# A change to a kernel

A Trainium2 kernel in Tile. Each change is traced through the code before it is run; then its result is given, and at the end why.

## The inputs

From the reference program:

~~~python
D_MODEL = 1024
BATCH = 1
SEQ = 512
DEPTH = 2
HEAD_DIM = 64
N_HEADS = D_MODEL // HEAD_DIM
BRANCH_WIDTH = N_HEADS * HEAD_DIM
N_MIXERS = 2
DILATED_PAIRS = ((128, 1), (512, 4), (2048, 16))
N_DIL_GROUPS = len(DILATED_PAIRS)
T5_BUCKETS = 32
T5_MAX_DISTANCE = 1024
GRID_W = 64
NA_ROWS = 8
NA_COLS = 16
NA_COL_BLOCK = 16
NA_SLAB = NA_COL_BLOCK + NA_COLS
RMS_EPS = 1e-6
NEG_INF = -1e30
N_A_LAYERS = (DEPTH + N_MIXERS - 1) // N_MIXERS
N_B_LAYERS = DEPTH // N_MIXERS
A_IN_COLS = N_DIL_GROUPS * 3 * BRANCH_WIDTH + BRANCH_WIDTH
B_IN_COLS = 4 * BRANCH_WIDTH
kernel_name = "hybrid_dilated_neighbourhood_encoder"
_drawn_inputs = setup_inputs
def setup_inputs(seed: int = 0) -> dict:
    key = jax.random.key(seed)
    ks = jax.random.split(key, 13)
    f32 = jnp.float32
    x = jax.random.normal(ks[0], (BATCH, SEQ, D_MODEL), f32)
    norm_gain = 1.0 + 0.02 * jax.random.normal(ks[1], (DEPTH, D_MODEL), f32)
    a_w_in = jax.random.normal(ks[2], (N_A_LAYERS, D_MODEL, A_IN_COLS), f32) * D_MODEL ** -0.5
    a_w_out = jax.random.normal(ks[3], (N_A_LAYERS, BRANCH_WIDTH, D_MODEL), f32) * BRANCH_WIDTH ** -0.5
    a_q_gain = 1.0 + 0.02 * jax.random.normal(ks[4], (N_A_LAYERS, N_DIL_GROUPS, HEAD_DIM), f32)
    a_k_gain = 1.0 + 0.02 * jax.random.normal(ks[5], (N_A_LAYERS, N_DIL_GROUPS, HEAD_DIM), f32)
    t5_bias = 0.1 * jax.random.normal(ks[6], (N_DIL_GROUPS * N_HEADS, T5_BUCKETS), f32)
    b_w_in = jax.random.normal(ks[7], (N_B_LAYERS, D_MODEL, B_IN_COLS), f32) * D_MODEL ** -0.5
    b_w_out = jax.random.normal(ks[8], (N_B_LAYERS, BRANCH_WIDTH, D_MODEL), f32) * BRANCH_WIDTH ** -0.5
    b_q_gain = 1.0 + 0.02 * jax.random.normal(ks[9], (N_B_LAYERS, HEAD_DIM), f32)
    b_k_gain = 1.0 + 0.02 * jax.random.normal(ks[10], (N_B_LAYERS, HEAD_DIM), f32)
    b_rpb = 0.1 * jax.random.normal(ks[11], (N_B_LAYERS, N_HEADS, 2 * NA_ROWS - 1, 2 * NA_COLS - 1), f32)
    return {"x": x, "norm_gain": norm_gain, "a_w_in": a_w_in, "a_w_out": a_w_out,
            "a_q_gain": a_q_gain, "a_k_gain": a_k_gain, "t5_bias": t5_bias,
            "b_w_in": b_w_in, "b_w_out": b_w_out, "b_q_gain": b_q_gain,
            "b_k_gain": b_k_gain, "b_rpb": b_rpb}
def setup_inputs(seed=0):
    import zlib
    import numpy as np
    out = dict(_drawn_inputs(seed))
    spreads = {}
    factors = {'norm_gain': 8.0,
     'a_q_gain': 8.0,
     'a_k_gain': 8.0,
     't5_bias': 8.0,
     'b_q_gain': 8.0,
     'b_k_gain': 8.0,
     'b_rpb': 7.248}
    for name, (base, spread) in spreads.items():
        noise = np.random.default_rng([zlib.crc32(name.encode()), seed]).standard_normal(out[name].shape)
        drawn = base * np.exp(spread * noise) if base else spread * noise
        out[name] = __import__('jax').numpy.asarray(drawn.astype(out[name].dtype))
    for name, factor in factors.items():
        out[name] = (out[name] * factor).astype(out[name].dtype)
    return out
~~~

## The kernel

This version passes the check below. Parts that the changes do not touch are left out, as marked.

~~~python
import math
from contextlib import ExitStack
from itertools import chain, cycle
import numpy as np
import concourse.bass as bass
import concourse.tile as tile
from concourse import mybir
from concourse.masks import make_identity
from concourse._compat import with_exitstack
F32 = mybir.dt.float32
F32R = mybir.dt.float32r
I32 = mybir.dt.int32
AF = mybir.ActivationFunctionType
ALU = mybir.AluOpType
AX = mybir.AxisListType
PSUM = bass.MemoryType.PSUM
DRAM = bass.MemoryType.DRAM
P = 128
S = 512
D = 1024
DH = 64
NHC = 8
KT = 8
EPS = 1e-6
SCALE = DH ** -0.5
BIG = 1e30
EXT = S + 64
A_HC = 1280 * KT
A_OUT = A_HC * NHC
B_IN = A_OUT + KT * D
B_HC = 512 * KT
B_OUT = B_IN + B_HC * NHC
W_COLS = B_OUT + KT * D
# ... lines 34 to 46 left out
):
    nc = tc.nc
    ctx.enter_context(tc.manual_schedule(engines={mybir.EngineType.PE}))
    cp = ctx.enter_context(tc.tile_pool(name="cp", bufs=1))
    big = ctx.enter_context(tc.tile_pool(name="big", bufs=1))
    wp = ctx.enter_context(tc.tile_pool(name="wp", bufs=3))
    wk = ctx.enter_context(tc.tile_pool(name="wk", bufs=2))
    ps_acc = ctx.enter_context(tc.tile_pool(name="ps_acc", bufs=4, space=PSUM))
    ps_log = ctx.enter_context(tc.tile_pool(name="ps_log", bufs=2, space=PSUM))
    ps_tp = ctx.enter_context(tc.tile_pool(name="ps_tp", bufs=1, space=PSUM))
    ps_o = ctx.enter_context(tc.tile_pool(name="ps_o", bufs=1, space=PSUM))
    dr = ctx.enter_context(tc.tile_pool(name="dr", bufs=1, space=DRAM))
    def sb(t, off, dims):
        return bass.AP(t.tensor, t.offset + off, [t.ap[0]] + dims)
    mid_rc = lambda t: sb(t, 64, [[128, 3], [1, 8], [8, 16]])
    edge_rc = lambda t: sb(t, 0, [[448, 2], [1, 8], [8, 8]])
    mid_q = lambda t: sb(t, 0, [[128, 3], [16, 8], [1, 16]])
    edge_q = lambda t: sb(t, 384, [[64, 2], [8, 8], [1, 8]])
    mid_o = lambda t: sb(t, 64, [[128, 3], [16, 8], [1, 16]])
    edge_o = lambda t: sb(t, 0, [[448, 2], [8, 8], [1, 8]])
    mid_cr = lambda t: sb(t, 64, [[128, 3], [1, 16], [16, 8]])
    edge_cr = lambda t: sb(t, 0, [[448, 2], [1, 8], [8, 8]])
    mid_n = lambda t: sb(t, 64, [[128, 3], [8, 16], [1, 8]])
    edge_n = lambda t: sb(t, 0, [[448, 2], [8, 8], [1, 8]])
    ident = cp.tile([P, P], F32, name="ident")
    make_identity(nc, ident)
    xm_d = dr.tile([S, D], F32, name="xm_d")
    l0_d = dr.tile([16, 4, 400], F32, name="l0_d")
    l12_d = dr.tile([16, 512], F32, name="l12_d")
    r_d = dr.tile([EXT, 1], F32, name="r_d")
    lb_d = dr.tile([P, 376], F32, name="lb_d")
    gb_d = dr.tile([P, 248], F32, name="gb_d")
    vh = [cp.tile([P, 4, 192], F32R, name=f"vh{i}") for i in range(2)]
    vl = [cp.tile([P, 4, 192], F32R, name=f"vl{i}") for i in range(2)]
    v12 = [cp.tile([P, 2, 4, 192], F32, name=f"v12_{i}") for i in range(2)]
    for i in range(2):
        nc.gpsimd.memset(vh[i].bitcast(F32)[:, :, 64:128], 1.0)
        nc.gpsimd.memset(vl[i].bitcast(F32)[:, :, 64:128], 0.0)
        nc.gpsimd.memset(
            v12[i].rearrange("p a b c -> p (a b) c")[:, :, 64:128], 1.0
        )
    pt_edge = {
        0: cp.tile([P, 512], F32, name="p_first"),
        3: cp.tile([P, 512], F32, name="p_last"),
    }
    nc.gpsimd.memset(pt_edge[0][:, 0:64], 0.0)
    nc.gpsimd.memset(pt_edge[3][:, 448:512], 0.0)
    hn_h = big.tile([P, KT, EXT], F32R, name="hn_h")
    hn_l = big.tile([P, KT, EXT], F32R, name="hn_l")
    x_all = big.tile([P, 4, D], F32, tag="y", name="x_all")
    y_l = big.tile([P, KT, S], F32R, name="y_l")
    def rsqrt(eng, r, ss, n, scale):
        v = wk.tile([P, 24], F32, tag="nv", name="nv", bufs=1)
        a = wk.tile([P, 24], F32, tag="na", name="na")
        eng.tensor_scalar(v[:, :n], ss, scale, EPS, op0=ALU.mult, op1=ALU.add)
        eng.tensor_scalar(
            r.bitcast(I32), v[:, :n].bitcast(I32), -0.5, float(0x5F3759DF), op0=ALU.mult, op1=ALU.add
        )
        for _ in range(3):
# ... lines 106 to 114 left out
    def split(raw, n):
        h = wp.tile([P, 512], F32R, tag="wh", name="wh", bufs=4)[:, :n]
        l = wp.tile([P, 512], F32R, tag="wl", name="wl", bufs=4)[:, :n]
        nc.scalar.copy(h, raw)
        turn[0] += 1
        eng = nc.gpsimd if turn[0] * 2 % 5 < 2 else nc.vector
        eng.tensor_sub(l, raw, h.bitcast(F32))
        return h, l
    def order_a(hc):
        return "qkgc" if hc == 0 else "kcqg" if hc == NHC - 1 else "kcgq"
    def blocks():
        for hc in range(NHC):
            b = hc * A_HC
            block = {"k": (b + 896 * KT, 256), "c": (b + 384 * KT, 512), "g": (b + 1152 * KT, 128), "q": (b, 384)}
            yield from (block[i] for i in order_a(hc))
        yield A_OUT, D
        for hc in range(NHC):
            b = B_IN + hc * B_HC
            yield from ((b, 384), (b + 384 * KT, 128))
        yield B_OUT, D
    def loads():
        for off, n in blocks():
            if n == D:
                for k in (*range(KT - 1), *range(KT)):
                    yield w[:, off + k * D : off + (k + 1) * D], D, n
                for k in range(0, KT, 2):
                    o = w[:, off + k * D : off + (k + 2) * D].rearrange("p (k c) -> p k c", k=2)
                    yield o[:, :, 512:D], D, n
                continue
            per = 1024 // n if n != 384 else 2
            for k0 in range(0, KT, per):
                yield w[:, off + k0 * n : off + (k0 + per) * n], per * n, n
    behind = []
    def raws():
        queue = []
        for src, cols, n in loads():
            raw = wp.tile([P, 1024], F32, tag="wraw", name="wraw", bufs=3)
            dst = raw[:, :cols]
            if len(src.shape) == 3:
                dst = dst.rearrange("p (k c) -> p k c", k=2)
            nc.sync.dma_start(dst, src)
            if behind:
                behind.pop()()
            queue.append((raw, cols, n))
            if len(queue) > 2:
                yield queue.pop(0)
        yield from queue
    def splits():
        queue = []
        for raw, cols, n in raws():
            step = 512 if n != 384 else 384
            for c in range(0, cols, step):
                queue.append((*split(raw[:, c : c + step], step), min(n, step)))
                if len(queue) > 3:
                    yield queue.pop(0)
        yield from queue
    def steps():
        for h, l, n in splits():
            for c in range(0, h.shape[1], n):
                yield h[:, c : c + n], l[:, c : c + n]
    clock = [0.0]
    stamp = {(key, -1): 0 for key in ("k0", "k12", "q", "qk")}
    stamp |= {(key, -i, "y"): 0 for key in ("ya", "yb") for i in (1, 2)}
    def matmul(o, l, r, **kw):
        cols = max(r.free_size() / 2.4, l.free_size() / 1.2)
        clock[0] += cols if r.dtype == F32R else r.free_size() * 4 / 2.4 * l.free_size() / P
        nc.tensor.matmul(o, l, r, **kw)
    def transpose(o, i):
        clock[0] += 109
        nc.tensor.transpose(o, i, ident)
    def mm3(o, lh, ll, rh, rl, first, last):
        matmul(o, lh, rh, start=first, stop=False)
        matmul(o, lh, rl, start=False, stop=False)
        matmul(o, ll, rh, start=False, stop=last)
    def project(stat_h, stat_l, n, evac, guard, need=None, order=range(4)):
        acc = {i: ps_acc.tile([P, 512], F32, tag="acc", name="acc") for i in order}
        for k in range(KT):
            if need:
                yield need, min(k + 1, KT - 1)
            if k == KT - 1:
                yield guard
            h, l = next(wsteps)
            for i in order:
                mm3(acc[i][:, :n], stat_h(k, i), stat_l(k, i), h, l, k == 0, k == KT - 1)
                if k == KT - 1:
                    evac(i, acc[i])
                yield
    def project_gate(c0, acc):
        acc.append(ps_acc.tile([P, 512], F32, tag="acc", name="acc"))
        for k in range(KT):
            h, l = next(wsteps)
            mm3(acc[0], h, l, hn_h[:, k, c0 : c0 + S], hn_l[:, k, c0 : c0 + S], k == 0, k == KT - 1)
            yield
    def squares(raw, ss, i, ns):
        sq = wk.tile([P, 384], F32, tag="sq", name="sq")[:, : ns * 64]
        nc.gpsimd.tensor_mul(sq, raw[:, i, :], raw[:, i, :])
        nc.vector.tensor_reduce(
            ss[:, i * ns : (i + 1) * ns], sq.rearrange("p (a b) -> p a b", b=64), axis=AX.X, op=ALU.add
        )
    later = []
    def head_norm(raw, ss, ns, key):
        rs = wk.tile([P, 24], F32, tag="rs", name="rs")
        rsqrt(nc.vector if ns == 6 else nc.gpsimd, rs[:, : 4 * ns], ss[:, : 4 * ns], 4 * ns, 1.0 / DH)
        def scale():
            for i in range(4):
                v = raw[:, i, :].rearrange("p (a b) -> p a b", b=64)
                m = nc.vector.tensor_mul(
                    v, v, rs[:, i * ns : (i + 1) * ns].unsqueeze(2).to_broadcast([P, ns, 64])
                )
                if key == "raw":
                    tc.keep_in_program_order(m)
        if key == "raw":
            later.append(scale)
        else:
            scale()
    def transpose4(raw, c):
        tp = ps_tp.tile([P, 512], F32, tag="tp", name="tp")
        for i in range(4):
            transpose(tp[:, i * P : (i + 1) * P], raw[:, i, c : c + P])
        return tp
    def perm(t):
        return t.rearrange("p (t r j) -> p t j r", t=4, j=4)
    def tjr(t):
        return t.rearrange("p (t j r) -> p t j r", t=4, j=4)
    ng = cp.tile([P, 2, KT], F32, name="ng")
    rs_n = cp.tile([P, 4], F32, name="rs_n")
    rs_k0 = cp.tile([P, 4], F32, name="rs_k0")
    rs_k = cp.tile([P, 4], F32, name="rs_k")
    rs_all = y_l[:, KT - 1, :].bitcast(F32)
    def sum_squares(xt, ssq, t, hf, eng):
        junk = wk.tile([P, 512], F32, tag="p", name="junk")
        c = slice(512 * hf, 512 * hf + 512)
        col = ssq[:, 4 * hf + t : 4 * hf + t + 1]
        if eng == 0:
            i = nc.scalar.activation(junk, xt[:, c], AF.Square, accum_out=col)
            tc.keep_in_program_order(i)
            return
        i = nc.vector.tensor_tensor_reduce(
            out=junk, in0=xt[:, c], in1=xt[:, c], scale=1.0, scalar=0.0, op0=ALU.mult, op1=ALU.add, accum_out=col
        )
        tc.keep_in_program_order(i)
    def row_scale(ssq):
        nc.vector.tensor_add(ssq[:, :4], ssq[:, :4], ssq[:, 4:8])
        rsqrt(nc.vector, rs_n, ssq[:, :4], 4, 1.0 / D)
    def turn_x(xts, layer, k, dst):
        pool, tag = ((ps_tp, "tp"), (ps_log, "log"), (ps_log, "log"))[k % 3]
        n = len(xts)
        tp = pool.tile([P, 512], F32, tag=tag, name="tpn")[:, : n * P]
        for i, xt in enumerate(xts):
            transpose(tp[:, i * P : (i + 1) * P], xt[:, k * P : (k + 1) * P])
        g = ng[:, layer, k : k + 1]
        src, dh, dl = dst(tp, hn_h, hn_l)
        nc.scalar.activation(dh, src, AF.Copy, scale=g)
        nc.vector.scalar_tensor_tensor(dl, src, g, dh.bitcast(F32), op0=ALU.mult, op1=ALU.subtract)
    x_in = [x_all[:, t, :] for t in range(4)]
    def load_x(c0, c1):
        src = bass.AP(x.tensor, x.offset + c0, [[D, P], [P * D, 4], [1, c1 - c0]])
        nc.sync.dma_start(x_all[:, :, c0:c1], src)
    warm = cp.tile([P, 1], F32, name="warm")
# ... lines 274 to 282 left out
    wsteps = steps()
    wsteps = chain([next(wsteps)], wsteps)
    hg = cp.tile([P, 8], F32, name="hg")
    nc.sync.dma_start(hg, head_gain)
    gk = cp.tile([P, 4], F32, name="gk")
    for i, (a, b) in enumerate(((0, 3), (1, 4), (2, 5), (6, 7))):
        nc.vector.scalar_tensor_tensor(
            gk[:, i : i + 1], hg[:, a : a + 1], -SCALE, hg[:, b : b + 1], op0=ALU.mult, op1=ALU.mult
        )
    ssq_a = wk.tile([P, 24], F32, tag="ss", name="ssq")
    def scales_a():
        row_scale(ssq_a)
        nc.sync.dma_start(bass.AP(r_d.tensor, r_d.offset + 64, [[1, P], [P, 4]]), rs_n)
        nc.sync.dma_start(r_d[0:64, :], rs_n[64:P, 3:4])
        line = lambda o, *dims: bass.AP(r_d.tensor, r_d.offset + o, [list(d) for d in dims])
        nc.sync.dma_start(rs_k0, line(0, (1, P), (P, 4)))
        nc.sync.dma_start(rs_k, line(64, (4, P), (1, 4)))
        nc.sync.dma_start(rs_all, line(64, (0, P), (1, S)))
    def norm_a(k):
        turn_x(x_in, 0, k, lambda tp, h, l: (tp, h[:, k, 64:EXT], l[:, k, 64:EXT]))
        for h in (hn_h, hn_l):
            nc.gpsimd.tensor_copy(h[:, k, 0:64], h[:, k, EXT - 64 : EXT].bitcast(F32))
    def bias_lines():
        oh = wk.tile([32, 896], F32, tag="rawq", name="oh", bufs=1)
        nc.sync.dma_start(oh, onehot)
        t5 = wk.tile([32, 48], F32, tag="sq", name="t5")
        nc.sync.dma_start(t5, t5t)
        mk = wk.tile([16, 896], F32, tag="q12", name="mk", bufs=1)
        nc.sync.dma_start(mk, maskc)
        for g, (o, n) in enumerate(((0, 384), (384, 256), (640, 256))):
            pl = ps_log.tile([P, 512], F32, tag="log", name="pl")
# ... lines 314 to 318 left out
        rp = wk.tile([P, 248], F32, tag="sq", name="rp")
        nc.sync.dma_start(rp, rpb)
        nc.gpsimd.tensor_scalar(rp, rp, -1.0, None, op0=ALU.mult)
        lb = wk.tile([P, 376], F32, tag="sq", name="lb")
# ... lines 323 to 327 left out
    def project_qk(stat, n, ns, key, bufkey, hc, rs, more, guard, **kw):
        box = []
        def evac(i, acc):
            if not box:
                box.append(wk.tile([P, 4, ns * 64], F32, tag=bufkey, name=key, bufs=1))
                box.append(wk.tile([P, 24], F32, tag="ss", name="ss"))
            raw, ss = box
            nc.scalar.activation(raw[:, i, :], acc[:, : ns * 64], AF.Copy, scale=rs[:, i : i + 1])
            more(i, acc)
            squares(raw, ss, i, ns)
# ... lines 338 to 342 left out
    def gate_a(hc):
        acc = []
        yield from project_gate(64, acc)
        yield "ya", hc - 2, "y"
        gt = wk.tile([P, S], F32, tag="gt", name="gt")
        eg = wk.tile([P, S], F32, tag="eg", name="eg")
        nc.vector.tensor_mul(tjr(gt), perm(acc[0]), perm(rs_all))
        nc.scalar.activation(eg, gt, AF.Exp, scale=-1.0)
        st["gate", hc] = gt, eg
    def main_a(hc):
        def v12_out(i, acc):
            nc.vector.tensor_scalar(
                sb(v12[hc % 2], i * 192, [[768, 2], [128, 2], [1, 64]]),
                acc[:, 256:512].rearrange("p (g h c) -> p g h c", g=2, h=2),
                rs_k[:, i : i + 1], None, op0=ALU.mult,
            )
# ... lines 359 to 378 left out
    def q_a(hc):
        yield "wait", ("rawq", hc), 9250
        raw = st.pop(("rawq", hc))
        q0h = wk.tile([P, 512], F32R, tag="q0h", name="q0h", bufs=1)
        q0l = wk.tile([P, 512], F32R, tag="q0l", name="q0l", bufs=1)
        q12 = wk.tile([P, 2, 512], F32, tag="q12", name="q12", bufs=1)
        for g in range(3):
            tp = transpose4(raw, g * P)
            if g == 0:
              nc.scalar.copy(tjr(q0h), perm(tp))
              nc.vector.tensor_sub(tjr(q0l), perm(tp), tjr(q0h.bitcast(F32)))
            else:
              nc.vector.tensor_copy(tjr(q12[:, g - 1, :]), perm(tp))
            yield
        st["q", hc] = q0h, q0l, q12
        stamp["q", hc] = 0
    def k_a(hc):
        yield "wait", ("rawk0", hc), 7500
        k0h = wk.tile([P, EXT], F32R, tag="k0h", name="k0h", bufs=1)
        k0l = wk.tile([P, EXT], F32R, tag="k0l", name="k0l", bufs=1)
        tp = transpose4(st.pop(("rawk0", hc)), 0)
        put_k([
            (k0h[:, d : d + n], k0l[:, d : d + n], tp[:, s : s + n]) for d, s, n in ((512, 0, 64), (64, 64, 448))], 0)
        stamp["k0", hc] = 0
        yield 2750
        yield "wait", ("rawk", hc), 10000
        k12 = wk.tile([P, 2, 512], F32, tag="k12", name="k12", bufs=1)
        raw = st.pop(("rawk", hc))
        for g in range(2):
            tp = transpose4(raw, g * P)
            nc.vector.tensor_scalar(k12[:, g, :], tp, gk[:, g + 1 : g + 2], None, op0=ALU.mult)
            yield
        st["k", hc] = k0h, k0l, k12
        stamp["k12", hc] = 0
    def put_v(hc, i, src, rs):
        s = src.rearrange("p (h c) -> p h c", h=2)
        dh = sb(vh[hc % 2], i * 192, [[128, 2], [1, 64]])
        dl = sb(vl[hc % 2], i * 192, [[128, 2], [1, 64]])
        r = rs[:, i : i + 1]
        nc.scalar.activation(dh, s, AF.Copy, scale=r)
        nc.vector.scalar_tensor_tensor(dl, s, r, dh.bitcast(F32), op0=ALU.mult, op1=ALU.subtract)
    def put_k(parts, g):
        for dh, _, src in parts:
            nc.scalar.activation(dh, src, AF.Copy, scale=gk[:, g : g + 1])
        for dh, dl, src in parts:
            nc.vector.scalar_tensor_tensor(
                dl, src, gk[:, g : g + 1], dh.bitcast(F32), op0=ALU.mult, op1=ALU.subtract
            )
    def accumulate(mms, per):
        for i, (d, l, r) in enumerate(mms):
            matmul(d, l, r, start=(i == 0), stop=(i == len(mms) - 1))
            if i % per == per - 1 and i + 1 < len(mms):
                yield
    def gate_head(hd, o, gt, eg):
        a, b = (slice(0, 64), slice(64, 128)) if hd == 0 else (slice(64, 128), slice(0, 64))
        nc.vector.scalar_tensor_tensor(eg[a], eg[a], 1.0, o[b], op0=ALU.add, op1=ALU.mult)
        nc.vector.tensor_mul(gt[a], gt[a], o[a])
    def gate_out(hc, gt, eg, permuted, last):
        yield "tail"
        if permuted:
            pairs = ((lambda t: t.rearrange("p (t j r) -> p t r j", t=4, j=4),
                      lambda t: t.rearrange("p (t r j) -> p t r j", t=4, j=4)),)
        else:
            pairs = ((mid_cr, mid_n), (edge_cr, edge_n))
        for c in range(0, S, P):
            q = slice(c, c + P)
            r = nc.vector.reciprocal(eg[:, q], eg[:, q])
            tc.keep_in_program_order(r)
            if last and permuted:
                nc.vector.tensor_mul(gt[:, q], gt[:, q], eg[:, q])
                src = gt[:, q].rearrange("p (j r) -> p r j", j=4)
                h = st["y_h"][:, hc, q].rearrange("p (r j) -> p r j", j=4)
                l = y_l[:, hc, q].rearrange("p (r j) -> p r j", j=4)
                nc.scalar.copy(h, src)
                nc.vector.tensor_sub(l, src, h.bitcast(F32))
            yield
        if last and permuted:
            return
        eng = nc.vector if last else nc.gpsimd
        eng.tensor_mul(gt, gt, eg)
        for src, dst in pairs:
            h, l = dst(st["y_h"][:, hc, :]), dst(y_l[:, hc, :])
            nc.scalar.copy(h, src(gt))
            eng.tensor_sub(l, src(gt), h.bitcast(F32))
        stamp["ya" if permuted else "yb", hc, "y"] = 0
        yield
    def bias_a(hc):
        e0 = wk.tile([P, 2, 256], F32, tag="e0", name="e0")
        e12 = wk.tile([P, 4, 224], F32, tag="e12", name="e12")
        for hd in range(2):
# ... lines 469 to 473 left out
            for g in range(2):
# ... lines 475 to 477 left out
                )
        return e0, e12
    def bias_b(hc):
        e = wk.tile([P, 2, 384], F32, tag="e12", name="eb")
        for hd in range(2):
# ... lines 483 to 486 left out
            )
            for i, st in enumerate((120, 56)):
                nc.sync.dma_start(
                    e[64 * i : 64 * i + 64, hd, 256:384],
                    bass.AP(gb_d.tensor, gb_d.offset + r0 * 248 + st, [[248, 8], [-8, 8], [1, P]]),
                )
        return e
    def attn_a(hc, tail):
        e0, e12 = st.pop(("e", hc))
        q0h, q0l, q12 = st.pop(("q", hc))
        k0h, k0l, k12 = st.pop(("k", hc))
        gt, eg = st.pop(("gate", hc))
        pts = {}
        def scores(hd, t):
            hs = slice(64 * hd, 64 * hd + 64)
            if t == 0:
                pts[hd] = (
                    wk.tile([P, 1024], F32R, tag="pth", name="pth"),
                    wk.tile([P, 1024], F32R, tag="ptl", name="ptl"),
                    wk.tile([P, 2, 512], F32, tag="pt12", name="pt12"),
                )
            cs, n = (64, 192) if t == 0 else (0, 192) if t == 3 else (0, 256)
            g0 = 256 if t == 3 else cs
            g1 = 0 if t == 3 else 256
            lg = ps_log.tile([P, 512], F32, tag="log", name="log")
            ks = P * t + cs
            qs = slice(P * t, P * t + P)
            mm3(lg[:, g0 : g0 + n], q0h[hs, qs], q0l[hs, qs], k0h[hs, ks : ks + n], k0l[hs, ks : ks + n], True, False)
            for g in range(2):
                for j in range(4):
                    c = P * t + 32 * j
                    matmul(
                        lg[32 * j : 32 * j + 32, g1 + P * g : g1 + P * g + P],
                        q12[hs, g, c : c + 32],
                        k12[hs, g, P * j : P * j + P],
                        start=False,
                        stop=(g == 1),
                    )
            pr = pt_edge[t] if t in pt_edge else wk.tile([P, 512], F32, tag="p", name="p")
            mn = wk.tile([P, 2], F32, tag="mn", name="mn")
            nc.vector.tensor_tensor_reduce(
                out=pr[:, g0 : g0 + n],
                in0=lg[:, g0 : g0 + n],
                in1=e0[:, hd, cs : cs + n],
                scale=1.0,
                scalar=3.0e38,
                op0=ALU.add,
                op1=ALU.min,
                accum_out=mn[:, 0:1],
            )
            v = lambda t_: t_[:, g1 : g1 + 256].rearrange("p (g c) -> p g c", g=2)
            nc.vector.tensor_tensor_reduce(
                out=v(pr),
                in0=v(lg),
                in1=e12[:, 2 * hd : 2 * hd + 2, 96 - 32 * t : 224 - 32 * t],
                scale=1.0,
                scalar=mn[:, 0:1],
                op0=ALU.add,
                op1=ALU.min,
                accum_out=mn[:, 1:2],
            )
            lo, hi = (64, 512) if t == 0 else (0, 448) if t == 3 else (0, 512)
            nc.scalar.activation(pr[:, lo:hi], pr[:, lo:hi], AF.Exp, bias=mn[:, 1:2], scale=-1.0)
            return pr, v
        def turn_p(hd, t, pr, v):
            pth, ptl, pt12 = pts[hd]
            tp = ps_tp.tile([P, 512], F32, tag="tp", name="tp")
            for i in range(4):
                transpose(tp[:, i * P : (i + 1) * P], pr[:, i * P : (i + 1) * P])
            b0 = 256 if t == 3 else 0
            ph = pth[:, 256 * t : 256 * t + 256]
            nc.scalar.copy(ph, tp[:, b0 : b0 + 256])
            nc.vector.tensor_sub(ptl[:, 256 * t : 256 * t + 256], tp[:, b0 : b0 + 256], ph.bitcast(F32))
            nc.scalar.copy(pt12[:, :, P * t : P * t + P], v(tp))
        def weigh(hd):
            pth, ptl, pt12 = pts.pop(hd)
            o = ps_o.tile([P, 512], F32, tag="o", name="o")
            vs = slice(64 * hd, 64 * hd + P)
            mms = []
            for g in range(2):
                for j in range(4):
                    mms.append((tjr(o)[:, :, j, :], v12[hc % 2][:, g, j, vs], tjr(pt12[:, g, :])[:, :, j, :]))
            for c in range(4):
                if c:
                    m, d = (lambda t_: t_[:, 256 * c - P : 256 * c + P]), o[:, P * c - P : P * c + P]
                else:
                    m, d = (lambda t_: sb(t_, 0, [[896, 2], [1, P]])), sb(o, 0, [[384, 2], [1, P]])
                for lhs, rhs in ((vh, pth), (vh, ptl), (vl, pth)):
                    mms.append((d, lhs[hc % 2][:, c, vs], m(rhs)))
            yield from accumulate(mms, 5)
            gate_head(hd, o, gt, eg)
        yield from attend(scores, turn_p, weigh, tail, hc == NHC - 1 and "ya")
        yield from gate_out(hc, gt, eg, True, hc == NHC - 1)
    def attend(scores, turn_p, weigh, tail, last):
        units = [(hd, t) for hd in range(2) for t in range(4)]
        held = {}
        pv = iter(())
        for i in range(len(units) + 2):
            if i < len(units):
                held[i] = scores(*units[i])
                yield
            if i >= 2:
                turn_p(*units[i - 2], *held.pop(i - 2))
                yield
            next(tail, None)
            if i == 5:
                pv = weigh(0)
            elif i > 5:
                next(pv, None)
                yield
        if last:
            stamp[last, "turned"] = 0
        for _ in tail:
            pass
        for _ in pv:
            yield
        yield
        for _ in weigh(1):
            yield
    def run(main, side):
        due, wait = [0.0], [None]
        def pump(until=None):
            while True:
                if until is not None and until in stamp:
                    return
                if wait[0] is not None:
                    key, delay = wait[0]
                    if key not in stamp:
                        assert until is None, (key, until)
                        return
                    due[0] = max(due[0], stamp[key] + delay)
                    wait[0] = None
                if until is None and clock[0] < due[0]:
                    return
                v = next(side, "end")
                if v == "end":
                    assert until is None or until in stamp, until
                    return
                if isinstance(v, tuple):
                    wait[0] = v[1:]
                else:
                    due[0] = clock[0] + (next(gap[0]) if v is None else v)
        for m in main:
            if m is not None:
                pump(m)
            pump()
    gap = [cycle((1200,))]
    def out_product(key, sink):
        acc = {}
        def step(k, tiles, hf):
            h, l = next(wsteps)
            for t in tiles:
                c = P * t
                yh, yl = st["y_h"][:, k, c : c + P], y_l[:, k, c : c + P]
                n = 512 // len(acc[t, hf])
                for i, o in enumerate(acc[t, hf]):
                    c = slice(n * i, n * i + n)
                    mm3(o[:, :n], yh, yl, h[:, c], l[:, c], k == 0, k == KT - 1)
                    if k == KT - 1:
                        sink(t, hf, n * i, n * i + n, o[:, :n])
                yield
        for t in range(2):
            for hf in range(2):
                acc[t, hf] = [ps_acc.tile([P, 512], F32, tag="acc", name="acc")]
# ... lines 651 to 655 left out
        for t, hf, pool, tag in ((2, 0, ps_log, "log"), (2, 1, ps_log, "log"), (3, 0, ps_tp, "tp")):
            acc[t, hf] = [pool.tile([P, 512], F32, tag=tag, name="acc2")]
# ... lines 658 to 663 left out
        acc[3, 1] = [ps_acc.tile([P, 512], F32, tag="acc", name="acc") for _ in range(2 if key == "yb" else 1)]
        for k in range(KT):
            yield from step(k, (3,), 1)
    def residual(src):
        st["xr"] = []
        for t in range(4):
            xt = wk.tile([P, D], F32, tag=("pth", "ptl")[t % 2], name="xr")
            nc.sync.dma_start(xt, src[t * P : (t + 1) * P, :])
            st["xr"].append(xt)
# ... lines 673 to 685 left out
    def scales_b():
        row_scale(st.pop("ssq"))
        line = lambda o, *dims: bass.AP(r_d.tensor, r_d.offset + o, [list(d) for d in dims])
        for a in range(2):
            nc.sync.dma_start(line(a, (8, 64), (2, 4)), rs_n[64 * a : 64 * a + 64, :])
        nc.sync.dma_start(rs_n, line(0, (1, P), (P, 4)))
        nc.sync.dma_start(rs_all, line(0, (0, P), (1, S)))
    def norm_b(p, k):
        def dst(tp, h, l):
            o = k * EXT + 4 * p
            dims = [[1, 4], [8, 64]]
            return tp.rearrange("p (a c) -> p a c", a=4), sb(h, o, dims), sb(l, o, dims)
        turn_x(st["xr"][2 * p : 2 * p + 2], 1, k, dst)
    def sink_b(t, hf, a, b, acc):
        xt = st["xr"][t]
        c = slice(512 * hf + a, 512 * hf + b)
        nc.vector.tensor_add(xt[:, c], xt[:, c], acc)
        nc.sync.dma_start(out[t * P : (t + 1) * P, c], xt[:, c])
    def main_b(hc):
        yield from project_qk(
            lambda hn, k, i: hn[:, k, P * i : P * (i + 1)], 384, 4, "raw", "rawq", hc, rs_n,
            lambda i, acc: put_v(hc, i, acc[:, 256:384], rs_n),
            ("qk", hc - 1) if hc else ("rs", "b"),
            need="nb1" if hc == 0 else None,
        )
        acc = []
        yield from project_gate(0, acc)
        yield "yb", hc - 2, "y"
        gt = wk.tile([P, S], F32, tag="gt", name="gt")
        eg = wk.tile([P, S], F32, tag="eg", name="eg")
        for src, dst in ((mid_rc, mid_o), (edge_rc, edge_o)):
            tc.keep_in_program_order(nc.vector.tensor_mul(dst(gt), src(acc[0]), src(rs_all)))
        while later:
            later.pop()()
        nc.scalar.activation(eg, gt, AF.Exp, scale=-1.0)
        st["gate", hc] = gt, eg
    def side_b(hc, tail):
        yield "wait", ("raw", hc), 9250
        raw = st.pop(("raw", hc))
        e = st.pop(("e", hc))
        gt, eg = st.pop(("gate", hc))
        qh = wk.tile([P, 512], F32R, tag="q0h", name="qh", bufs=1)
        ql = wk.tile([P, 512], F32R, tag="q0l", name="ql", bufs=1)
        kh = wk.tile([P, EXT], F32R, tag="k0h", name="kh", bufs=1)[:, :S]
        kl = wk.tile([P, EXT], F32R, tag="k0l", name="kl", bufs=1)[:, :S]
        tp = transpose4(raw, 0)
        for src, dst in ((mid_rc(tp), mid_q(qh)), (edge_rc(tp), edge_q(qh))):
            nc.scalar.copy(dst, src)
        for src, h, l in (
            (mid_rc(tp), mid_q(qh), mid_q(ql)),
            (edge_rc(tp), edge_q(qh), edge_q(ql)),
        ):
            nc.vector.tensor_sub(l, src, h.bitcast(F32))
        yield 2500
        tp = transpose4(raw, P)
        put_k([(kh, kl, tp)], 3)
        stamp["qk", hc] = 0
        yield 1750
        pts = {}
        def scores(hd, b):
            hs = slice(64 * hd, 64 * hd + 64)
            if b == 0:
                pts[hd] = (
                    wk.tile([P, 1024], F32R, tag="pth", name="pth"),
                    wk.tile([P, 1024], F32R, tag="ptl", name="ptl"),
                )
            lg = ps_log.tile([P, 512], F32, tag="log", name="log")
            if b % 2:
                pr = wk.tile([P, 512], F32, tag="p", name="p")
            else:
                pr = wk.tile([P, 1024], F32, tag="pt12", name="pw")
            mn = wk.tile([P, 2], F32, tag="mn", name="mn")
            if b < 3:
                m = lambda t_: t_[hs, P * b : P * b + 256]
                parts = ((slice(0, P), slice(0, 256)),)
                n, ec = 256, 0
            else:
                m = lambda t_: sb(t_[hs], 0, [[384, 2], [1, P]])
                parts = ((slice(0, 64), slice(0, P)), (slice(64, P), slice(P, 256)))
                n, ec = 128, 256
            qs = slice(P * b, P * b + P)
            mm3(lg[:, 0:256], qh[hs, qs], ql[hs, qs], m(kh), m(kl), True, True)
            for rows, cols in parts:
                nc.vector.tensor_tensor_reduce(
                    out=pr[rows, 0:n],
                    in0=lg[rows, cols],
                    in1=e[rows, hd, ec : ec + n],
                    scale=1.0,
                    scalar=3.0e38,
                    op0=ALU.add,
                    op1=ALU.min,
                    accum_out=mn[rows, 0:1],
                )
            nc.scalar.activation(pr[:, 0:n], pr[:, 0:n], AF.Exp, bias=mn[:, 0:1], scale=-1.0)
            return pr, n
        def turn_p(hd, b, pr, n):
            pth, ptl = pts[hd]
            tp = ps_tp.tile([P, 512], F32, tag="tp", name="tp")
            for i in range(n // P):
                transpose(tp[:, i * P : (i + 1) * P], pr[:, i * P : (i + 1) * P])
            if b < 3:
                src = tp[:, 0:256]
                dst = lambda t_: t_[:, 64 + 256 * b : 320 + 256 * b]
            else:
                src = tp[:, 0:P].rearrange("p (a c) -> p a c", a=2)
                dst = lambda t_: sb(t_, 0, [[832, 2], [1, 64]])
            nc.scalar.copy(dst(pth), src)
            nc.vector.tensor_sub(dst(ptl), src, dst(pth).bitcast(F32))
        def weigh(hd):
            pth, ptl = pts.pop(hd)
            o = ps_o.tile([P, 512], F32, tag="o", name="o")
            vs = slice(64 * hd, 64 * hd + P)
            mms = []
            for oc, pc, n, m, which in (
                (0, 0, 192, 0, (0,)),
                (192, 448, 256, 2, (0,)),
                (448, 832, 64, 3, (0,)),
                (320, 704, 128, 3, (0,)),
                (0, 0, 192, 0, (1, 2)),
                (192, 448, 256, 2, (1, 2)),
                (320, 704, 192, 3, (1, 2)),
                (64, 192, 256, 1, (0, 1, 2)),
            ):
                for i in which:
                    lhs, rhs = ((vh, pth), (vh, ptl), (vl, pth))[i]
                    mms.append((o[:, oc : oc + n], lhs[hc % 2][:, m, vs], rhs[:, pc : pc + n]))
            yield from accumulate(mms, 6)
            gate_head(hd, o, gt, eg)
        yield from attend(scores, turn_p, weigh, tail, hc == NHC - 1 and "yb")
        stamp["at", hc] = 0
        yield from gate_out(hc, gt, eg, False, hc == NHC - 1)
    def main():
        for hc in range(NHC):
            if hc:
                st["e", hc] = bias_a(hc)
# ... lines 821 to 823 left out
        st["e", 0] = bias_b(0)
        for hc in range(NHC):
            if hc > 1:
                yield "at", hc - 2
# ... lines 828 to 831 left out
    def side():
# ... lines 833 to 840 left out
        st["y_h"] = big.tile([P, KT, S], F32R, tag="y", name="y_h")
        bias_lines()
        st["e", 0] = bias_a(0)
        tail = iter(())
        for hc in range(NHC):
            yield from k_a(hc)
# ... lines 847 to 856 left out
        for _ in tail:
# ... lines 858 to 860 left out
        for p, ks, key in ((0, range(KT), (1, 1)), (1, range(4), (3, 0)), (1, range(4, KT), (3, 1))):
            yield "wait", ("x", *key), 600
            for k in ks:
# ... lines 864 to 867 left out
                if p == 0 and k == 7:
                    st["ssq"] = wk.tile([P, 24], F32, tag="ss", name="ssq")
# ... lines 870 to 876 left out
        tail = iter(())
        for hc in range(NHC):
# ... lines 879 to 885 left out
        for _ in tail:
# ... lines 887 to 890 left out
def _bucket(rel):
    half, exact = 16, 8
    n = np.abs(rel)
    nf = np.maximum(n, 1).astype(np.float32)
    large = exact + (
        np.log(nf / np.float32(exact)) / np.float32(math.log(1024 / exact)) * np.float32(half - exact)
    ).astype(np.int32)
    large = np.minimum(large, half - 1)
    return np.where(rel > 0, half, 0) + np.where(n < exact, n, large)
def _constants():
    oh = np.zeros((32, 896), np.float32)
    mask = np.zeros((16, 896), np.float32)
    for base, n, mid, dil, step in ((0, 384, 191, 1, 1), (384, 256, 127, 4, 1), (640, 256, 127, 4, 4)):
        rel = np.arange(n) - mid
        ok = (np.abs(rel) <= 64 * step) & (rel % step == 0) & (np.arange(n) <= 2 * mid)
        oh[_bucket(rel * dil), base + np.arange(n)] = 1.0
        oh[:, base : base + n] *= ok
        mask[:, base : base + n] = np.where(ok, 0.0, BIG)
    return oh, mask
def _layout(x, norm_gain, a_w_in, a_w_out, a_q_gain, a_k_gain, t5_bias,
# ... lines 911 to 914 left out
    wb, wbo = f(b_w_in)[0].reshape(KT, P, -1), f(b_w_out)[0].reshape(KT, P, D)
    def cols(w, starts):
        blk = np.concatenate([w[:, :, s : s + P] for s in starts], axis=2)
        return blk.transpose(1, 0, 2).reshape(P, -1)
    parts = []
    for hc in range(NHC):
# ... lines 921 to 926 left out
    for hc in range(NHC):
# ... lines 928 to 938 left out
_NAMES = ["x", "w", "norm_gain", "head_gain", "t5t", "rpb", "onehot", "maskc"]
def kernel(**inputs):
# ... lines 941 to 943 left out
    arrays, args = {}, []
    for name, a in zip(_NAMES, _layout(**inputs)):
        a = np.ascontiguousarray(a)
        arrays[f"in_{name}"] = a
        args.append(nc.dram_tensor(f"in_{name}", a.shape, mybir.dt.from_np(a.dtype), kind="ExternalInput").ap())
    args.append(nc.dram_tensor("out_0", (S, D), F32, kind="ExternalOutput").ap())
# ... lines 950 to 955 left out
~~~

## The check

Each version is built for the chip and then run in the instruction-level simulator with its race detector on. The run must end, and the outputs must be finite and agree with the reference within bounds. A version can fail by a data race, a semaphore race, a deadlock, NaN or inf, wrong values, a read of memory that it has not written, or a refusal by the build. The simulator fills memory that was never written with NaN and refuses most reads of bytes that still belong to an earlier tile. Tile gives a tile its slot at its first write; tiles of one tag take their slots in the order in which the code first writes them, while other ready work may be reordered; a deadlock over slots is found when the kernel is built.

## Change 1, to the kernel above

~~~diff
--- before.py
+++ after.py
@@ -85,12 +85,6 @@
         nc.gpsimd.memset(
             v12[i].rearrange("p a b c -> p (a b) c")[:, :, 64:128], 1.0
         )
-    pt_edge = {
-        0: cp.tile([P, 512], F32, name="p_first"),
-        3: cp.tile([P, 512], F32, name="p_last"),
-    }
-    nc.gpsimd.memset(pt_edge[0][:, 0:64], 0.0)
-    nc.gpsimd.memset(pt_edge[3][:, 448:512], 0.0)
     hn_h = big.tile([P, KT, EXT], F32R, name="hn_h")
     hn_l = big.tile([P, KT, EXT], F32R, name="hn_l")
     x_all = big.tile([P, 4, D], F32, tag="y", name="x_all")
@@ -175,9 +169,9 @@
     clock = [0.0]
     stamp = {(key, -1): 0 for key in ("k0", "k12", "q", "qk")}
     stamp |= {(key, -i, "y"): 0 for key in ("ya", "yb") for i in (1, 2)}
-    def matmul(o, l, r, **kw):
+    def matmul(o, l, r, share=1, **kw):
         cols = max(r.free_size() / 2.4, l.free_size() / 1.2)
-        clock[0] += cols if r.dtype == F32R else r.free_size() * 4 / 2.4 * l.free_size() / P
+        clock[0] += (cols if r.dtype == F32R else r.free_size() * 4 / 2.4 * l.free_size() / P) / share
         nc.tensor.matmul(o, l, r, **kw)
     def transpose(o, i):
         clock[0] += 109
@@ -186,6 +180,11 @@
         matmul(o, lh, rh, start=first, stop=False)
         matmul(o, lh, rl, start=False, stop=False)
         matmul(o, ll, rh, start=False, stop=last)
+    def mm3_heads(os, lh, ll, rh, rl, last):
+        for n, (l, r) in enumerate(((lh, rh), (lh, rl), (ll, rh))):
+            for hd in range(2):
+                hs = slice(64 * hd, 64 * hd + 64)
+                matmul(os[hd], l(hs), r(hs), share=2, start=(n == 0), stop=(last and n == 2))
     def project(stat_h, stat_l, n, evac, guard, need=None, order=range(4)):
         acc = {i: ps_acc.tile([P, 512], F32, tag="acc", name="acc") for i in order}
         for k in range(KT):
@@ -242,7 +241,7 @@
     rs_k = cp.tile([P, 4], F32, name="rs_k")
     rs_all = y_l[:, KT - 1, :].bitcast(F32)
     def sum_squares(xt, ssq, t, hf, eng):
-        junk = wk.tile([P, 512], F32, tag="p", name="junk")
+        junk = wk.tile([P, 512], F32, tag="p", name="junk", bufs=4)
         c = slice(512 * hf, 512 * hf + 512)
         col = ssq[:, 4 * hf + t : 4 * hf + t + 1]
         if eng == 0:
@@ -429,6 +428,9 @@
             matmul(d, l, r, start=(i == 0), stop=(i == len(mms) - 1))
             if i % per == per - 1 and i + 1 < len(mms):
                 yield
+    def out_bank(hd, last):
+        pool, tag = (ps_log, "log") if hd and not last else (ps_o, "o")
+        return pool.tile([P, 512], F32, tag=tag, name="o")
     def gate_head(hd, o, gt, eg):
         a, b = (slice(0, 64), slice(64, 128)) if hd == 0 else (slice(64, 128), slice(0, 64))
         nc.vector.scalar_tensor_tensor(eg[a], eg[a], 1.0, o[b], op0=ALU.add, op1=ALU.mult)
@@ -497,33 +499,43 @@
         k0h, k0l, k12 = st.pop(("k", hc))
         gt, eg = st.pop(("gate", hc))
         pts = {}
-        def scores(hd, t):
-            hs = slice(64 * hd, 64 * hd + 64)
+        def scores(t):
             if t == 0:
-                pts[hd] = (
-                    wk.tile([P, 1024], F32R, tag="pth", name="pth"),
-                    wk.tile([P, 1024], F32R, tag="ptl", name="ptl"),
-                    wk.tile([P, 2, 512], F32, tag="pt12", name="pt12"),
-                )
+                for hd in range(2):
+                    pts[hd] = (
+                        wk.tile([P, 1024], F32R, tag="pth", name="pth"),
+                        wk.tile([P, 1024], F32R, tag="ptl", name="ptl"),
+                        wk.tile([P, 2, 512], F32, tag="pt12", name="pt12"),
+                    )
             cs, n = (64, 192) if t == 0 else (0, 192) if t == 3 else (0, 256)
             g0 = 256 if t == 3 else cs
             g1 = 0 if t == 3 else 256
-            lg = ps_log.tile([P, 512], F32, tag="log", name="log")
-            ks = P * t + cs
+            lgs = [ps_log.tile([P, 512], F32, tag="log", name="log") for _ in range(2)]
+            ks = slice(P * t + cs, P * t + cs + n)
             qs = slice(P * t, P * t + P)
-            mm3(lg[:, g0 : g0 + n], q0h[hs, qs], q0l[hs, qs], k0h[hs, ks : ks + n], k0l[hs, ks : ks + n], True, False)
+            mm3_heads(
+                [lg[:, g0 : g0 + n] for lg in lgs],
+                lambda hs: q0h[hs, qs], lambda hs: q0l[hs, qs], lambda hs: k0h[hs, ks], lambda hs: k0l[hs, ks], False,
+            )
             for g in range(2):
                 for j in range(4):
                     c = P * t + 32 * j
-                    matmul(
-                        lg[32 * j : 32 * j + 32, g1 + P * g : g1 + P * g + P],
-                        q12[hs, g, c : c + 32],
-                        k12[hs, g, P * j : P * j + P],
-                        start=False,
-                        stop=(g == 1),
-                    )
-            pr = pt_edge[t] if t in pt_edge else wk.tile([P, 512], F32, tag="p", name="p")
-            mn = wk.tile([P, 2], F32, tag="mn", name="mn")
+                    for hd in range(2):
+                        hs = slice(64 * hd, 64 * hd + 64)
+                        matmul(
+                            lgs[hd][32 * j : 32 * j + 32, g1 + P * g : g1 + P * g + P],
+                            q12[hs, g, c : c + 32],
+                            k12[hs, g, P * j : P * j + P],
+                            share=2,
+                            start=False,
+                            stop=(g == 1),
+                        )
+            return [softmax(hd, t, lgs[hd], cs, n, g0, g1) for hd in range(2)]
+        def softmax(hd, t, lg, cs, n, g0, g1):
+            pr = wk.tile([P, 512], F32, tag="p", name="p", bufs=4)
+            mn = wk.tile([P, 2], F32, tag="mn", name="mn", bufs=4)
+            if t in (0, 3):
+                nc.gpsimd.memset(pr[:, 0:64] if t == 0 else pr[:, 448:512], 0.0)
             nc.vector.tensor_tensor_reduce(
                 out=pr[:, g0 : g0 + n],
                 in0=lg[:, g0 : g0 + n],
@@ -560,7 +572,7 @@
             nc.scalar.copy(pt12[:, :, P * t : P * t + P], v(tp))
         def weigh(hd):
             pth, ptl, pt12 = pts.pop(hd)
-            o = ps_o.tile([P, 512], F32, tag="o", name="o")
+            o = out_bank(hd, hc == NHC - 1)
             vs = slice(64 * hd, 64 * hd + P)
             mms = []
             for g in range(2):
@@ -578,30 +590,24 @@
         yield from attend(scores, turn_p, weigh, tail, hc == NHC - 1 and "ya")
         yield from gate_out(hc, gt, eg, True, hc == NHC - 1)
     def attend(scores, turn_p, weigh, tail, last):
-        units = [(hd, t) for hd in range(2) for t in range(4)]
         held = {}
-        pv = iter(())
-        for i in range(len(units) + 2):
-            if i < len(units):
-                held[i] = scores(*units[i])
+        for i in range(5):
+            if i < 4:
+                held[i] = scores(i)
                 yield
-            if i >= 2:
-                turn_p(*units[i - 2], *held.pop(i - 2))
-                yield
+            if i:
+                for hd, args in enumerate(held.pop(i - 1)):
+                    turn_p(hd, i - 1, *args)
+                    yield
+                    next(tail, None)
             next(tail, None)
-            if i == 5:
-                pv = weigh(0)
-            elif i > 5:
-                next(pv, None)
-                yield
         if last:
             stamp[last, "turned"] = 0
         for _ in tail:
             pass
-        for _ in pv:
-            yield
-        yield
-        for _ in weigh(1):
+        for hd in range(2):
+            for _ in weigh(hd):
+                yield
             yield
     def run(main, side):
         due, wait = [0.0], [None]
@@ -742,29 +748,33 @@
         stamp["qk", hc] = 0
         yield 1750
         pts = {}
-        def scores(hd, b):
-            hs = slice(64 * hd, 64 * hd + 64)
+        def scores(b):
             if b == 0:
-                pts[hd] = (
-                    wk.tile([P, 1024], F32R, tag="pth", name="pth"),
-                    wk.tile([P, 1024], F32R, tag="ptl", name="ptl"),
-                )
-            lg = ps_log.tile([P, 512], F32, tag="log", name="log")
-            if b % 2:
-                pr = wk.tile([P, 512], F32, tag="p", name="p")
+                for hd in range(2):
+                    pts[hd] = (
+                        wk.tile([P, 1024], F32R, tag="pth", name="pth"),
+                        wk.tile([P, 1024], F32R, tag="ptl", name="ptl"),
+                    )
+            lgs = [ps_log.tile([P, 512], F32, tag="log", name="log") for _ in range(2)]
+            if b < 3:
+                m = lambda t_, hs: t_[hs, P * b : P * b + 256]
             else:
-                pr = wk.tile([P, 1024], F32, tag="pt12", name="pw")
-            mn = wk.tile([P, 2], F32, tag="mn", name="mn")
+                m = lambda t_, hs: sb(t_[hs], 0, [[384, 2], [1, P]])
+            qs = slice(P * b, P * b + P)
+            mm3_heads(
+                [lg[:, 0:256] for lg in lgs],
+                lambda hs: qh[hs, qs], lambda hs: ql[hs, qs], lambda hs: m(kh, hs), lambda hs: m(kl, hs), True,
+            )
+            return [softmax(hd, b, lgs[hd]) for hd in range(2)]
+        def softmax(hd, b, lg):
+            pr = wk.tile([P, 512], F32, tag="p", name="p", bufs=4)
+            mn = wk.tile([P, 2], F32, tag="mn", name="mn", bufs=4)
             if b < 3:
-                m = lambda t_: t_[hs, P * b : P * b + 256]
                 parts = ((slice(0, P), slice(0, 256)),)
                 n, ec = 256, 0
             else:
-                m = lambda t_: sb(t_[hs], 0, [[384, 2], [1, P]])
                 parts = ((slice(0, 64), slice(0, P)), (slice(64, P), slice(P, 256)))
                 n, ec = 128, 256
-            qs = slice(P * b, P * b + P)
-            mm3(lg[:, 0:256], qh[hs, qs], ql[hs, qs], m(kh), m(kl), True, True)
             for rows, cols in parts:
                 nc.vector.tensor_tensor_reduce(
                     out=pr[rows, 0:n],
@@ -793,7 +803,7 @@
             nc.vector.tensor_sub(dst(ptl), src, dst(pth).bitcast(F32))
         def weigh(hd):
             pth, ptl = pts.pop(hd)
-            o = ps_o.tile([P, 512], F32, tag="o", name="o")
+            o = out_bank(hd, hc == NHC - 1)
             vs = slice(64 * hd, 64 * hd + P)
             mms = []
             for oc, pc, n, m, which in (
~~~

### Trace

1. The hunks in order.
- `pt_edge` (two 2048 B `cp` tiles) and its two memsets are removed.
- `matmul` gains `share`, which alters only `clock`.
- `mm3_heads` is new: three products for both heads, alternating heads, with `os[0]` and `os[1]` as outputs.
- `junk` takes `bufs=4` on tag "p".
- `out_bank` is new: "log" for head 1 unless it is the last hc, else "o".
- `attn_a.scores(t)` does both heads with two "log" tiles. `softmax` takes "p" and "mn" at `bufs=4` and memsets the edge columns.
- Both `weigh` functions use `out_bank`.
- `attend` has 5 trips, and both weighs come after all turns.
- `side_b.scores(b)` does both heads, and `pr` is always tag "p".

2. SBUF space. Removed: 4096 B. Added: "p" goes from 2 to 4 slots, 4096 B; "mn" goes from 2 to 4 slots, at most 64 B with padding.
- Printed tiles: `ident` 512, `vh`/`vl` 12288, `v12` 12288, `hn_h`/`hn_l` 36864, "y" and `y_l` 32768, "wh"/"wl"/"wraw" 28672, "rawq" 6144, "gt"/"eg" 8192, "sq" 3072, "k0h"/"k0l" 4608, "q0h"/"q0l" 4096, "q12"/"k12" 8192, "e0" 4096, "e12" 7168, "pth"/"ptl"/"pt12" 24576, "p" 8192. These sum to 201728.
- The key buffers from `project_qk` need about 2048 + 4096, giving 207872, plus roughly 1100 of small tiles.
- Usable space is about 208 KiB = 212992. The margin is near 4 KiB and the change uses 64 B of it. The hidden lines add nothing new, since the parent fitted.

3. PSUM space: 4 + 2 + 1 + 1 = 8 banks, unchanged.

4. Are all columns of `pr` written in A, now that `pt_edge` is gone? t=0: memset 0:64, `g0`=64 with n=192 gives 64:256, `g1`=256 gives 256:512. t=3: `g1`=0 gives 0:256, `g0`=256 gives 256:448, memset 448:512. t=1, 2: 0:256 and 256:512. The exp runs over 64:512 or 0:448, so the zeros stay zero. `turn_p` transposes all 512 written columns. The memset is GpSimd on SBUF, which is legal, and it is a tracked write of the same tile. No stale byte is left.

5. "p" slots. `attend`: i=0 scores(0) takes 2; i=1 scores(1) takes 2 more, then turn(0) frees 2; i=2 scores(2) takes those 2, turn(1) frees; i=3 likewise; i=4 turn(3) only. At most 4 are live. On the in-order PE the turn(0) transposes precede scores(2), so the slots for scores(2) do not depend on later PE work. "mn" is freed by the exp.

6. "log" slots. Each t takes both. scores(1) waits until VectorE has read both tiles of t=0. Those reads need `pr` slots (step 5), `e0` and `e12`, none of which need later PE work. No cycle.

7. Does `weigh(1)` in "log" block anyone? For hc 0..6 it takes one slot once a scores(3) tile has been read, and it is freed by `gate_head(1)`, which needs only `o`, `eg` and `gt`. The next "log" user on the side is scores(0) of the next hc, later in PE order. In main the only "log" user printed is `out_product`, with its (2,0) and (2,1) tiles held until k=7. k=7 needs `y_h` of hc 7, hence both weighs. With a "log" bank for the last weigh(1) that would be a cycle, but `if hd and not last` sends it to "o". The second "o" waits for `gate_head(0)`, which follows weigh(0) directly. The cycle is avoided.

8. `stamp[last, "turned"]` now comes before weigh(0) too. What follows it may take "log" and "tp". All scores and turns are emitted by then, and the weighs need neither. The exact point where main asks for the stamp is left out.

9. Two heads at once on the array. Head 0 reads partitions 0:64 and head 1 reads 64:128, so they are different row tiles. The Trainium skill's page on PSUM warns that two TensorE writes from different row tiles must not meet in one bank. Here each head has its own `lg`, and two live [P,512] F32 tiles are two banks. The fp32 matmuls also use `lgs[hd]`. Within a bank the row tile is constant until the slot passes on, and that hand-over waits for a VectorE read. Clean.

10. Accumulation flags. Each bank gets `start=(n == 0)` once, from its own head, over 128 output partitions. The `start=False` group matmuls in A then hit columns whose bits were cleared and overwrite. For g=0 and g=1 the columns are disjoint, and for j the quadrants are disjoint. B passes `last=True`, so stop is set at n=2. The alternation of heads does not cross banks, so one start cannot clear the other's sum.

11. B operands. `m(kh, hs)` for b=3 is `sb(t_[hs], 0, [[384,2],[1,P]])`: offset and `ap[0]` come from the sliced partitions, giving columns 0:128 and 384:512, the same bytes as before. b<3 gives 128b : 128b+256, at most 512. `pr` needs 256 columns of 512, and `turn_p` transposes n/128 = 2 or 1 blocks, all written.

12. "pth"/"ptl"/"pt12" have 2 slots each. Both heads are now live together and exactly fill them. First writes are in `turn_p(0,0)` and `turn_p(1,0)`, which need the previous hc's weighs, emitted earlier. B no longer takes "pt12". `xr` also uses "pth" and "ptl". Could its load be stuck between live heads? Its callers are left out; the tiles can be written only after the weighs release them, and the weighs use no `xr`.

13. Weigh(0) is now later. Can main overwrite `vh[hc % 2]` or `v12` before the hc-2 weighs are emitted? These are persistent tiles, so emission order decides.
- B: `yield "at", hc - 2` comes first, and `stamp["at", hc]` follows `attend`, after both weighs.
- A: the printed guards are `k0`/`k12` stamps. `k_a(hc-1)` begins the side's next trip, which comes after `attn_a(hc-2)` has been run to its "tail", after both weighs. The guard arguments in `main_a` are left out, but the stamp's position relative to the weighs is unchanged.

14. Is `tail` drained? i=0 gives 1 step and i=1..4 give 3 each, 13 in all, and `for _ in tail` follows. The "y" stamps still come before the weighs, so `gt`/`eg` guards are met. The reciprocals read `eg` after `gate_head` of the previous hc, emitted earlier.

15. Clock change. `share=2` only moves the interleaving; main's guards still pump by stamp. The assertion in `pump` needs a side wait whose key main has not stamped; those edges (`rawq`, `rawk0`, `rawk`, `raw`, `x`) are unchanged.

16. Names. `softmax` in A gets cs, n, g0, g1 and defines `v` inside. `turn_p(hd, i - 1, *args)` receives (pr, v) or (pr, n). `hc` is in scope for both `out_bank` calls. `gate_head` has one PSUM input per instruction as before.

17. Weighing. No printed line gives a fault. The riskiest new access is head 1's output in the score banks beside a held `out_product`; `if hd and not last` closes it. The paired row tiles are kept apart by `lgs[hd]`. What remains is the hidden scheduling code around the residual load and the thin SBUF margin. The forecast is a pass.

Verdict before the run: it passes the check (chance of passing: 85 in 100).

### Result

The version passed the check. It also gave the right result on a Trainium2 chip.

## Why change 1 passed

A near version deadlocked:

~~~text
DeadlockException: Deadlock detected!
Tile eb_8509 (needed by I-8510, InstDMACopy from kernel.py::486) is waiting for a slot of tag 'e12' of pool 'wk' (bufs=2); all of that tag's slots are held by eb_7835, eb_8115.
Tile o_7503 (needed by I-7504, InstMatmult from kernel.py::175) is waiting for a slot of tag 'log' of pool 'ps_log' (bufs=2); all of that tag's slots are held by acc2_7454, acc2_7455.
Tile wraw_7538 (needed by I-7539, InstDMACopy from kernel.py::149) is waiting for a slot of tag 'wraw' (without tag= or offset=, a tile's tag is its name) of pool 'wp' (bufs=3); all of that tag's slots are held by wraw_7428, wraw_7477, wraw_7509.
[cut]
~~~

From that version to this one:

~~~diff
--- before.py
+++ after.py
@@ -429,6 +429,6 @@
             if i % per == per - 1 and i + 1 < len(mms):
                 yield
-    def out_bank(hd):
-        pool, tag = ((ps_o, "o"), (ps_log, "log"))[hd]
+    def out_bank(hd, last):
+        pool, tag = (ps_log, "log") if hd and not last else (ps_o, "o")
         return pool.tile([P, 512], F32, tag=tag, name="o")
     def gate_head(hd, o, gt, eg):
@@ -573,5 +573,5 @@
         def weigh(hd):
             pth, ptl, pt12 = pts.pop(hd)
-            o = out_bank(hd)
+            o = out_bank(hd, hc == NHC - 1)
             vs = slice(64 * hd, 64 * hd + P)
             mms = []
@@ -804,5 +804,5 @@
         def weigh(hd):
             pth, ptl = pts.pop(hd)
-            o = out_bank(hd)
+            o = out_bank(hd, hc == NHC - 1)
             vs = slice(64 * hd, 64 * hd + P)
             mms = []
~~~

The most exposed place is head 1's output bank in the last `hc`. `out_product` in main puts its `acc2` tiles for (2,0) and (2,1) in "log", which has two slots. PE is scheduled manually in the code's order. Those tiles end only at `k == KT - 1`, and that step reads `st["y_h"][:, k, ...]`, which both weighs of the last `hc` feed through `gate_out`.

The near version sent head 1 to "log" in every `hc`. Its message shows `o_7503`, needed by a matmul, waiting for "log" while `acc2_7454` and `acc2_7455` hold both slots. The accumulators wait for the output, and the output waits for a slot. The waits on "wraw" and "e12" are likely consequences. The ids likely place this `o` in the first layer, before the named `eb` tiles. The second layer has the same construction, but its fault is not run.

The line that closes it is `pool, tag = (ps_log, "log") if hd and not last else (ps_o, "o")`. In the last `hc`, head 1 reuses "o", which needs only `gate_head(0)`, already traced before `weigh(1)`. The slot cycle comes from the message; its release chain is read from the code. Score pairs use separate `lgs[hd]` banks; the PSUM skill page says that different row tiles cannot access the same bank at the same time.

The trace in hindsight. The forecast was right. Step 7 decided it: it named the (2,0) and (2,1) tiles, the need for `y_h` of hc 7, and the `if hd and not last` branch. The near message confirms that cycle. Step 13 is false in "the printed guards are `k0`/`k12` stamps": the code prints those stamps, but no printed guard in `main_a` uses them; its lines are left out. Its closing for the first layer therefore rested on unseen lines. Step 7's release at k=7 agrees with the printed sink, though part of `out_product` is hidden. Step 12 left the residual load open and step 2 a margin near 4 KiB; the pass settles both for this version. The correct chip run supports the paired row tiles of step 9.

To carry over. When a tile is moved into a PSUM tag that another generator also uses, check the last trip, where that generator may hold every slot until a result that depends on the moved tile.
